# One transformer layer with latent attention, pooled mixing and gated embedding

A Trainium2 kernel in Tile, and a series of changes to it. Each change is traced through the code, then its result is given.

The kernel runs one layer over 1024 prompt tokens and 128 sample tokens, cut into `NT` = 3 blocks of `TB` = 384 columns. fp32 operands are split into a high and a low F32R part by `split`, and `mm3` adds three matmuls in PSUM to recover most of the precision. Phase 1 projects the input with weights streamed by `load_w`; row factors and latent factors run as generators, which `k.later` starts and each `k.tick()` moves on to the next `yield`. Later phases attend over the prompt and the cached samples and apply the output and embedding gates, passing data through DRAM scratch. Dependencies between engines are tracked per tile, and a tag with `bufs=n` has n slots that its tiles take in the order of their first writes.

## The inputs

The reference program's inputs, by name, type and shape:

~~~text
x_prompt: float32 [1, 1024, 2048]
x_sample: float32 [8, 16, 2048]
cache_ckv: float32 [1, 8, 1024, 256]
cache_krope: float32 [1, 8, 1024, 64]
state_pool: float32 [1, 8, 15, 1024]
p_prompt: float32 [1, 1, 1024, 256]
p_sample: float32 [1, 8, 16, 256]
norm_g: float32 [1, 2048]
w_in: float32 [1, 2048, 3904]
q_norm_g: float32 [1, 512]
w_uq: float32 [1, 512, 1536]
kv_norm_g: float32 [1, 256]
w_ukv: float32 [1, 256, 2048]
q_nope_g: float32 [1, 128]
q_rope_g: float32 [1, 64]
k_nope_g: float32 [1, 128]
k_rope_g: float32 [1, 64]
w_pool: float32 [1, 4, 256, 256]
pool_scale: float32 [1, 1024]
w_out: float32 [1, 2048, 2048]
ple_norm_g: float32 [1, 2048]
w_ple_gate: float32 [1, 2048, 2048]
b_ple_gate: float32 [1, 2048]
w_ple: float32 [1, 256, 2048]
~~~

## The kernel

This version passes the check below. Parts that the changes do not touch are left out, as marked.

~~~python
from contextlib import ExitStack
import concourse.bass as bass
from concourse import mybir
F32 = mybir.dt.float32
F32R = mybir.dt.float32r
I32 = mybir.dt.int32
AF = mybir.ActivationFunctionType
ALU = mybir.AluOpType
AX = mybir.AxisListType
PSUM = bass.MemoryType.PSUM
DRAM = bass.MemoryType.DRAM
D = 2048
SEQ = 1024
NB = 8
NS = 16
NTOK = SEQ + NB * NS
P = 128
KT = D // P
TB = 384
NT = NTOK // TB
HIST = 15
H = 8
DN = 128
DR = 64
QR = 512
KVR = 256
EPS = 1e-6
SCALE = (DN + DR) ** -0.5
NEG = -1e30
RSQRT_SEED = 1597463007.0
WKC = 4
GAINS = (("norm_g", KT), ("ple_norm_g", KT), ("q_norm_g", 4), ("kv_norm_g", 2), ("b_ple_gate", KT), ("pool_scale", 8),
         ("q_nope_g", 1), ("k_nope_g", 1))
class K:
    def __init__(self, tc, io):
        self.tc, self.nc, self.io = tc, tc.nc, io
        self.n = 0
        self.queue = []
    def later(self, gen):
        if next(gen, self) is not self:
            self.queue.append(gen)
    def tick(self):
        self.queue = [g for g in self.queue if next(g, self) is not self]
    def name(self, s):
        self.n += 1
        return f"{s}_{self.n}"
    def t(self, pool, shape, tag, dt=F32, **kw):
        return pool.tile(shape, dt, tag=tag, name=self.name(tag), **kw)
    def split(self, hi, lo, src, scale=None, eng=None):
        nc = self.nc
        eng = eng or nc.vector
        if scale is None:
            nc.scalar.activation(hi, src, AF.Copy)
            eng.tensor_tensor(lo, src, hi, ALU.subtract)
        else:
            nc.scalar.activation(hi, src, AF.Copy, scale=scale)
            eng.scalar_tensor_tensor(lo, src, scale, hi, ALU.mult, ALU.subtract)
    def mm3(self, out, sh, sl, mh, ml, start, stop):
        mm = self.nc.tensor.matmul
        mm(out, sh, mh, start=start, stop=False)
        mm(out, sl, mh, start=False, stop=False)
        self.last = mm(out, sh, ml, start=False, stop=stop)
    def rsqrt(self, pool, y, v, tag):
        ve = self.nc.vector
        shape = list(y.shape)
        a = self.t(pool, shape, tag + "a")
        ve.tensor_scalar(y.bitcast(I32), v.bitcast(I32), -0.5, RSQRT_SEED, ALU.mult, ALU.add)
        for _ in range(3):
            ve.tensor_tensor(a[:], y, y, ALU.mult)
            ve.scalar_tensor_tensor(a[:], a[:], -0.5, v, ALU.mult, ALU.mult)
            ve.scalar_tensor_tensor(y, a[:], 1.5, y, ALU.add, ALU.mult)
    def spread(self, pool, ps, out, r):
        nc = self.nc
        n = r.shape[1]
        rb = self.t(pool, [P, n, P], "sq")
        nc.vector.tensor_copy(rb[:], r[:].unsqueeze(2).to_broadcast([P, n, P]))
        for j in range(n):
            nc.tensor.transpose(ps[:, j * P:(j + 1) * P], rb[:, j, :], self.ident[:])
        nc.scalar.activation(out[:], ps[:, :n * P], AF.Copy)
def load_w(k, wp, src, chunks=range(KT // WKC), scales=None, bufs=5):
    nc = k.nc
    out = {}
    for c in chunks:
        raw = k.t(wp, [P, WKC, P], "wraw", bufs=3)
        nc.sync.dma_start(raw[:], src[:, c * WKC:(c + 1) * WKC, :])
        hi = k.t(wp, [P, WKC, P], "wh", F32R, bufs=bufs)
        lo = k.t(wp, [P, WKC, P], "wl", F32R, bufs=bufs)
        if scales is None:
            k.split(hi[:], lo[:], raw[:])
        else:
            for j in range(WKC):
                kt = c * WKC + j
                k.split(hi[:, j, :], lo[:, j, :], raw[:, j, :], scales[:, kt:kt + 1])
        out[c] = (hi, lo)
    return out
def project(k, ps, w, xh, xl, kts=range(KT)):
    for i, kt in enumerate(kts):
        hi, lo = w[kt // WKC]
        j = kt % WKC
        k.mm3(ps, hi[:, j, :], lo[:, j, :], xh[:, i, :], xl[:, i, :], i == 0, i == len(kts) - 1)
def phase1(k, sc):
    tc, nc, io = k.tc, k.nc, k.io
    es, left = ExitStack(), ExitStack()
    ap = [left.enter_context(tc.tile_pool(name="p1a", bufs=1, reuse_waits="tile")),
          es.enter_context(tc.tile_pool(name="p1b", bufs=1, side="right", reuse_waits="tile"))]
    wp = es.enter_context(tc.tile_pool(name="p1w", bufs=1, side="right", reuse_waits="tile"))
    rp = es.enter_context(tc.tile_pool(name="p1r", bufs=1, side="right", reuse_waits="tile"))
    mp = es.enter_context(tc.tile_pool(name="p1m", bufs=1, space=PSUM, reuse_waits="tile"))
    xh, xl = zip(*[[k.t(ap[t > 0], [P, KT, TB], f"A{t}{x}", F32R) for x in "hl"] for t in range(NT)])
    R = [k.t(rp, [P, TB], f"R{t}") for t in range(NT)]
    def mm_bank():
        return k.t(mp, [P, 512], "mm", bufs=4)
    def aux_bank():
        return k.t(mp, [P, 512], "aux", bufs=2)
    cts = [("ckv", 20), ("ckv", 21), ("kr", 0)] + [("cq", 16 + i) for i in range(4)]
    cts += [("gp", 8 + i) for i in range(8)] + [("u", i) for i in range(8)]
    def weights(kind, ct):
        if kind != "kr":
            return load_w(k, wp, io["w_in"][ct])
        out = []
        for c in range(KT // WKC):
            raw = k.t(wp, [P, WKC, DR], "wraw", bufs=3)
            nc.sync.dma_start(raw[:], io["w_kr"][:, c * WKC:(c + 1) * WKC, :])
            hl = k.t(wp, [P, WKC, P], "wh", F32R, bufs=5)
            k.split(hl[:, :, :DR], hl[:, :, DR:], raw[:])
            out.append(hl)
        return out
# ... lines 128 to 131 left out
    with tc.tile_pool(name="p1x", bufs=1, side="right", reuse_waits="tile") as xp:
        for t in range(NT):
            for a, b in ([(0, 1), (1, 2)] if t == 0 else [(0, 2)]) + [(j, j + 2) for j in range(2, KT, 2)]:
                raw = k.t(xp, [P, 2, TB], "xraw", bufs=8)
                nc.sync.dma_start(raw[:, :b - a, :], io["xT"][t][:, a:b, :])
                if t == 0 and a % WKC == 0:
                    w0.update(load_w(k, wp, io["w_in"][cts[0][1]], [a // WKC]))
                if t == 0 and a == 0:
                    consts(k)
                for i in range(a, b):
                    k.split(xh[t][:, i, :], xl[t][:, i, :], raw[:, i - a, :], k.norm_g[:, i:i + 1])
    nc.sync.dma_start(k.ident[:], io["ident"])
    stats = [(k.t(rp, [P, 3, 4], f"part{t}"), k.t(rp, [P, 3], f"ssq{t}"), k.t(rp, [P, 3], f"inv{t}")) for t in range(NT)]
    def row_factor(xp, t, j):
        part, v, r = stats[t]
        for i in range(4):
            raw = k.t(xp, [P, D // 4], "xnat", bufs=3)
            nc.scalar.dma_start(raw[:], io["xN"][3 * t + j][:, i * D // 4:(i + 1) * D // 4])
            nc.scalar.activation(raw[:], raw[:], AF.Square, accum_out=part[:, j, i:i + 1])
        if j == 2:
            nc.vector.tensor_reduce(v[:], part[:], AX.X, ALU.add)
            nc.vector.tensor_scalar(v[:], v[:], 1.0 / D, EPS, ALU.mult, ALU.add)
            k.rsqrt(xp, r[:], v[:], "rs")
            yield
            yield
            yield
            k.spread(xp, aux_bank(), R[t], r)
    def latent_factor(lp, kind, t, acc):
        yield
        yield
        a = aux_bank()
        for j in range(3):
            nc.tensor.matmul(a[:, j:j + 1], acc[:, j * P:(j + 1) * P], k.ones[:, :1], start=True, stop=True)
        r = stats[t][2]
        v = k.t(lp, [P, 3], "lv")
        s = k.t(lp, [P, 3], "ls")
        nc.vector.tensor_tensor(v[:], r[:], r[:], ALU.mult)
        nc.vector.scalar_tensor_tensor(v[:], a[:, :3], 1.0 / (KVR if kind == "ckv" else QR), v[:], ALU.mult, ALU.mult)
        nc.vector.tensor_scalar_add(v[:], v[:], EPS)
        k.rsqrt(lp, s[:], v[:], "lrs")
        nc.vector.tensor_tensor(s[:], s[:], r[:], ALU.mult)
        yield
        yield
        out = k.t(lp, [P, TB], "srow")
        k.spread(lp, aux_bank(), out, s)
        nc.sync.dma_start(sc["s_" + kind][t][:], out[:])
    def gated(pool, kind, n, t, w):
        ps = mm_bank()
        project(k, ps[:, :TB], w, xh[t], xl[t])
        k.tick()
        ev = k.t(pool, [P, TB], "ev", bufs=3)
        nc.vector.tensor_tensor(ev[:], ps[:, :TB], R[t][:], ALU.mult)
        nc.scalar.activation(ev[:], ev[:], AF.Silu)
        nc.sync.dma_start(sc[kind][t][:, n, :], ev[:])
    with tc.tile_pool(name="p1c", bufs=1, side="right", reuse_waits="tile") as lp:
        kc = k.t(lp, [P, 9, DR], "kc")
        ks = k.t(lp, [P, 9, DR], "ks")
        rope_tables(k, lp, kc, ks, io["k_rope_g2"], 1.0)
        acc = {}
        for i, (kind, ct) in enumerate(cts[:7]):
            w, wn = (w0 if i == 0 else wn), weights(*cts[i + 1])
            for t in range(NT):
                ps = mm_bank()
                if kind == "kr":
                    for kt in range(KT):
                        st = w[kt // WKC][:, kt % WKC, :]
                        nc.tensor.matmul(ps[:, :TB], st, xh[t][:, kt, :], start=kt == 0, stop=False)
                        nc.tensor.matmul(ps[:, :TB], st, xl[t][:, kt, :], start=False, stop=kt == KT - 1)
                    k.tick()
                    k.later(rope_key(k, lp, aux_bank, ps, R[t], kc, ks, t, sc))
                    continue
                project(k, ps[:, :TB], w, xh[t], xl[t])
                k.tick()
                for j in range(6 * i + 2 * t, min(6 * i + 2 * t + 2, 9)):
                    k.later(row_factor(lp, *divmod(j, 3)))
                first = ct in (20, 16)
                last = ct in (21, 19)
                n = ct - (20 if kind == "ckv" else 16)
                ev = k.t(lp, [P, TB], "ev", bufs=3)
                nc.scalar.activation(ev[:], ps[:, :TB], AF.Copy)
                nc.sync.dma_start(sc[kind][t][:, n, :], ev[:])
                if first:
                    acc[t] = k.t(lp, [P, TB], f"acc{t}")
                    nc.vector.tensor_tensor(acc[t][:], ev[:], ev[:], ALU.mult)
                else:
                    sq = k.t(lp, [P, TB], "sq")
                    nc.vector.tensor_tensor(sq[:], ev[:], ev[:], ALU.mult)
                    nc.vector.tensor_tensor(acc[t][:], acc[t][:], sq[:], ALU.add)
                if last:
                    k.later(latent_factor(lp, kind, t, acc[t]))
        for i in range(2):
            w, wn = wn, weights(*cts[8 + i])
            for t in range(NT):
                gated(lp, "gp", i, t, w)
    with tc.tile_pool(name="p1p", bufs=1, side="right", reuse_waits="tile") as pp:
        inv = k.t(pp, [P, 16], "inv")
        nc.sync.dma_start(inv[:], io["inv_cnt"])
        pool = Pool(k, pp, aux_bank, inv, sc)
        late = None
        for i, (kind, ct) in enumerate(cts[9:]):
            w, wn = wn, weights(*(cts[10 + i] if 10 + i < len(cts) else ("gm", 22)))
            for t in range(NT):
# ... lines 234 to 238 left out
                if late:
                    pool.mix(*late)
                    late = None
                if ct % 2 == 0 and t == 0:
                    pool.weights(ct // 2)
                pool.tile(ct, t, ps, R[t])
                late = (ct // 2, t) if ct % 2 else None
        w, wn = wn, weights("gm", 23)
        for t in range(NT):
            gated(pp, "gm", 0, t, w)
            if t == 0:
                pool.mix(*late)
    gp = es.enter_context(tc.tile_pool(name="p1g", bufs=1, side="right", reuse_waits="tile"))
    for i in range(1, 8):
# ... lines 253 to 259 left out
    yield
def rope_tables(k, pool, tcos, tsin, gain2, scale):
    nc, io = k.nc, k.io
    g = k.t(pool, [P, 2, DR], "ropeg")
    nc.sync.dma_start(g[:], gain2.partition_broadcast(P))
    nc.sync.dma_start(tcos[:], io["rope_cos"])
    nc.sync.dma_start(tsin[:], io["rope_sin"])
    for tab, i in ((tcos, 0), (tsin, 1)):
        gb = g[:, i:i + 1, :].to_broadcast([P, 9, DR])
        nc.vector.scalar_tensor_tensor(tab[:], tab[:], float(scale), gb, ALU.mult, ALU.mult)
def rotate(k, out, xn, tmp, c, s, eng):
    h = DR // 2
    eng.tensor_tensor(tmp[..., :h], xn[..., h:], s[..., :h], ALU.mult)
    eng.tensor_tensor(tmp[..., h:], xn[..., :h], s[..., h:], ALU.mult)
    eng.tensor_tensor(xn, xn, c, ALU.mult)
    eng.tensor_tensor(out, xn, tmp, ALU.add)
def rope_key(k, lp, aux_bank, ps, R, kc, ks, t, sc):
    nc = k.nc
    x = k.t(lp, [P, TB], "ev", bufs=3)
# ... lines 279 to 309 left out
class Pool:
    def __init__(self, k, pp, aux_bank, inv, sc):
        self.k, self.pp, self.aux, self.inv, self.sc = k, pp, aux_bank, inv, sc
        self.d = {}
        self.prev = None
    def weights(self, g):
        k, pp = self.k, self.pp
        raw = k.t(pp, [P, 2, 256], "pwraw")
        k.nc.sync.dma_start(raw[:], k.io["w_pool"][g])
        self.wh = k.t(pp, [P, 2, 256], "pwh", F32R)
        self.wl = k.t(pp, [P, 2, 256], "pwl", F32R)
        k.split(self.wh[:], self.wl[:], raw[:])
    def window(self, u, n, out, w, lead=()):
        k, pp, nc = self.k, self.pp, self.k.nc
        L = n + HIST
# ... lines 325 to 383 left out
def consts(k):
    nc, io, cp = k.nc, k.io, k.cp
    n = io["gains"].shape[1]
    g = k.t(cp, [P, n], "gains")
    nc.sync.dma_start(g[:], io["gains"])
    o = 0
    for nm, w in GAINS:
        setattr(k, nm, g[:, o:o + w])
        o += w
    k.ident = k.t(cp, [P, P], "ident")
class Embed:
    def __init__(self, k, es, sc, banks, bufs=2):
        self.k, self.sc, self.banks, self.bufs = k, sc, banks, bufs
        self.at = None
        self.pl = es.enter_context(k.tc.tile_pool(name="p5a", bufs=1, side="right", reuse_waits="tile"))
        self.pp = es.enter_context(k.tc.tile_pool(name="p5p", bufs=1, space=PSUM, reuse_waits="tile"))
    def block(self, t, cts=range(KT), bank=None):
        k, nc, io, pl = self.k, self.k.nc, self.k.io, self.pl
        if t != self.at:
# ... lines 403 to 421 left out
class Shared:
    def __init__(self, k):
        self.left = ExitStack()
        pl = self.left.enter_context(k.tc.tile_pool(name="mid", bufs=1, reuse_waits="tile"))
        self.wkh = k.t(pl, [P, 2, H * DN], "wkh", F32R)
        self.wkl = k.t(pl, [P, 2, H * DN], "wkl", F32R)
    def late(self, k, es):
        pr = es.enter_context(k.tc.tile_pool(name="midr", bufs=1, side="right", reuse_waits="tile"))
        NQ = H * NS
        self.qp = k.t(pr, [P, 2, NB, NQ], "qp")
        self.qr = k.t(pr, [P, NB, NQ], "qr")
        self.lnew = k.t(pr, [P, NB, NQ], "lnew")
        self.cnw = [k.t(pr, [P, KVR + 2], f"cnw{x}", F32R) for x in "hl"]
        for tl, v in zip(self.cnw, (1.0, 0.0)):
            k.nc.scalar.activation(tl[:, KVR:], k.ones[:, :2], AF.Copy, scale=v)
def phase2(k, sc, sh, fill):
    tc, nc, io = k.tc, k.nc, k.io
    NQ = H * NS
    es = ExitStack()
    pl = es.enter_context(tc.tile_pool(name="p2a", bufs=1, reuse_waits="tile"))
    def bank(tag):
        return k.t(pp, [P, 512], tag, bufs=5 if tag == "pb" else 2)
    def raw_w(shape, src):
        raw = k.t(pl, shape, "raw", bufs=2)
        nc.sync.dma_start(raw[:], src)
        return raw
# ... lines 448 to 464 left out
    def load_kv(c):
        sl = slice((c % 2) * 512, (c % 2 + 1) * 512)
        w = (wk, wv)[c // 2]
        k.split(w[0][:, :, sl], w[1][:, :, sl], raw_w([P, 2, 512], io["w_kv"][:, :, c * 512:(c + 1) * 512])[:])
# ... lines 469 to 490 left out
    def halves(x, r):
        for c in range(2):
            hs = slice(4 * c, 4 * c + 4)
            nc.vector.tensor_tensor(x[:, hs, :], x[:, hs, :], r[:, hs, :], ALU.mult)
    def keys(j):
        ch, cl, _ = ckv[j]
        kn = k.t(pw, [P, H, DN], "kn")
        vv = k.t(pw, [P, H, DN], "vv")
        for c in range(4):
            ps = bank("pb")
            w = (wk, wv)[c // 2]
            sl = slice((c % 2) * 512, (c % 2 + 1) * 512)
            for rt in range(2):
                k.mm3(ps[:], ch[:, rt, :], cl[:, rt, :], w[0][:, rt, sl], w[1][:, rt, sl], rt == 0, rt == 1)
            hs = slice(4 * (c % 2), 4 * (c % 2) + 4)
            src = ps[:].rearrange("p (h d) -> p h d", h=4)
            if c < 2:
                nc.scalar.activation(kn[:, hs, :], src, AF.Copy)
            else:
                nc.scalar.activation(vv[:, hs, :], src, AF.Copy)
        nc.sync.dma_start(sc["v"][:, :, j, :].rearrange("h p d -> p h d"), vv[:])
        r, = inv_norms(kn[:])
        halves(kn[:], r)
        return j, kn
    def keys_out(j, kn):
        kT = k.t(pw, [P, H, P], "T", bufs=2)
        for c in range(2):
            a = bank("pt")
            for i in range(4):
                nc.tensor.transpose(a[:, i * P:(i + 1) * P], kn[:, 4 * c + i, :], k.ident[:])
            nc.scalar.activation(kT[:, 4 * c:4 * c + 4, :], a[:].rearrange("p (h d) -> p h d", h=4), AF.Copy)
        nc.sync.dma_start(sc["kT"][:, :, j * P:(j + 1) * P].rearrange("h p q -> p h q"), kT[:])
    def queries(j):
        ch, cl, _ = cq[j]
        qn = k.t(pw, [P, H, DN + DR], "qn", bufs=2)
        for g in range(4):
            ps = bank("pb")
            for rt in range(4):
                k.mm3(ps[:, :TB], ch[:, rt, :], cl[:, rt, :], wq[g][0][:, rt, :], wq[g][1][:, rt, :], rt == 0, rt == 3)
            nc.scalar.activation(qn[:, 2 * g:2 * g + 2, :], ps[:, :TB].rearrange("p (h d) -> p h d", h=2), AF.Copy)
        r, rr = inv_norms(qn[:, :, :DN], qn[:, :, DN:])
        halves(qn[:, :, :DN], r)
        qr = k.t(pw, [P, H, DR], "qr", bufs=2)
        nc.vector.tensor_tensor(qr[:], qn[:, :, DN:], rr, ALU.mult)
        tmp = k.t(pw, [P, H, DR], "qtmp")
        rotate(k, qr[:], qr[:], tmp[:], qc[:, j:j + 1, :].to_broadcast([P, H, DR]),
               qs[:, j:j + 1, :].to_broadcast([P, H, DR]), nc.vector)
        return j, qn, qr
    def queries_out(j, qn):
        pos = slice(j * P, (j + 1) * P)
        qT = k.t(pw, [P, H, P], "T", bufs=2)
        for c in range(2):
            a = bank("pt")
            for i in range(4):
                nc.tensor.transpose(a[:, i * P:(i + 1) * P], qn[:, 4 * c + i, :DN], k.ident[:])
            nc.scalar.activation(qT[:, 4 * c:4 * c + 4, :], a[:].rearrange("p (h d) -> p h d", h=4), AF.Copy, scale=gqk[:])
        if j < 8:
            nc.sync.dma_start(sc["qT"][:, :, pos].rearrange("h p q -> p h q"), qT[:])
        return qT
    def rotary_out(j, qr):
        pos = slice(j * P, (j + 1) * P)
        rT = k.t(pw, [P, 4, P], "rT")
        a = bank("pt")
        for i in range(4):
            nc.tensor.transpose(a[:, i * P:(i + 1) * P], qr[:, 2 * i:2 * i + 2, :].rearrange("p h d -> p (h d)"), k.ident[:])
        nc.vector.tensor_copy(rT[:], a[:].rearrange("p (h d) -> p h d", h=4))
        nc.sync.dma_start(sc["qrT"][:, :, pos].rearrange("(a h) p q -> (h p) a q", h=2), rT[:])
    def hl(tag, shape, src):
        hi, lo = k.t(pw, shape, tag + "h", F32R), k.t(pw, shape, tag + "l", F32R)
        k.split(hi[:], lo[:], src)
        return hi, lo
    def latent_queries(g, q):
        w = hl("sw", [P, 4, KVR], raw_w([P, 4, KVR], io["w_kT"][:, 4 * g:4 * g + 4, :])[:])
        for rt in range(2):
            ps = k.t(pp, [P, 4, P], "pb", bufs=5)
            rs = slice(rt * P, (rt + 1) * P)
            for i in range(4):
                k.mm3(ps[:, i, :], w[0][:, i, rs], w[1][:, i, rs], q[0][:, i, :], q[1][:, i, :], True, True)
            for i in range(4):
                hs = slice((4 * g + i) * NS, (4 * g + i + 1) * NS)
                nc.vector.tensor_copy(sh.qp[:, rt, :, hs], ps[:, i, :].rearrange("p (b s) -> p b s", b=NB))
# ... lines 572 to 612 left out
    def rotary8():
        raw = k.t(pl, [P, H, P], "raw", bufs=2)
        for i in range(2):
            nc.sync.dma_start(raw[i * DR:(i + 1) * DR], sc["qrT"][:, :, SEQ:].rearrange("h p q -> p h q"))
        for h in range(H):
            nc.gpsimd.tensor_copy(sh.qr[:, :, h * NS:(h + 1) * NS], raw[:, h, :].rearrange("p (b s) -> p b s", b=NB))
    yield
    pp = es.enter_context(tc.tile_pool(name="p2p", bufs=1, space=PSUM, reuse_waits="tile"))
    pq = es.enter_context(tc.tile_pool(name="p2c", bufs=1, reuse_waits="tile"))
    pw = es.enter_context(tc.tile_pool(name="p2b", bufs=1, reuse_waits="tile"))
# ... lines 623 to 632 left out
    def key_steps(j):
        kp = keys(j)
        yield
        keys_out(*kp)
# ... lines 637 to 648 left out
    def run(gen):
        k.tick()
        k.later(gen)
# ... lines 652 to 676 left out
    def fill(t, cs):
        for c in cs:
            raw = k.t(pl, [P, TB], "mraw", bufs=6)
            nc.sync.dma_start(raw[:], sc["mixp"][t][:, c, :])
            k.split(mix[t][0][:, c, :], mix[t][1][:, c, :], raw[:], eng=(nc.gpsimd, nc.vector)[c % 2])
# ... lines 682 to 696 left out
def attend_prompt(k, sc):
    tc, nc, io = k.tc, k.nc, k.io
    es, left = ExitStack(), ExitStack()
    pl = left.enter_context(tc.tile_pool(name="p3a", bufs=1, reuse_waits="tile"))
    HW = 512
    krh = k.t(pl, [P, SEQ], "krh", F32R)
    krl = k.t(pl, [P, SEQ], "krl", F32R)
    def rope_keys():
        for t in range(NT):
            n = min(TB, SEQ - t * TB)
            raw = k.t(pl, [P, HW], "raw", bufs=4)
            nc.sync.dma_start(raw[:, :n], sc["krT2"][t][:, :n])
            sl = slice(t * TB, t * TB + n)
            k.split(krh[:, sl], krl[:, sl], raw[:, :n], eng=nc.gpsimd)
    def load(h, f):
        cols = slice(f * HW, (f + 1) * HW)
        eng = nc.gpsimd
        def pair(tag, src, shape):
            raw = k.t(pl, shape, "raw", bufs=4)
            nc.sync.dma_start(raw[:], src)
            hi = k.t(pl, shape, tag + "h", F32R, bufs=3)
            lo = k.t(pl, shape, tag + "l", F32R, bufs=3)
            k.split(hi[:], lo[:], raw[:], eng=eng)
            return hi, lo
# ... lines 721 to 730 left out
    class Head:
        def __init__(self, h, first):
            self.h = h
            self.parts = [first]
            self.pts = {}
            self.gate = k.t(wl, [P, SEQ], "gate")
            self.out = k.t(wl, [P, SEQ], "out")
            for t in range(NT):
                n = min(TB, SEQ - t * TB)
                nc.sync.dma_start(self.gate[:, t * TB:t * TB + n], sc["gm"][t][:, h, :n])
# ... lines 741 to 761 left out
        def turn(self, j, e):
            qq = slice((j % 2) * P, (j % 2 + 1) * P)
            for c in range(0, j + 1, 4):
# ... lines 765 to 769 left out
                for x in range(n):
                    nc.tensor.transpose(tp[:, x, :], e[:, (c + x) * P:(c + x + 1) * P], k.ident[:])
                nc.scalar.activation(pth[:, :n, qq], tp[:, :n, :], AF.Copy)
                nc.vector.tensor_tensor(ptl[:, :n, qq], tp[:, :n, :], pth[:, :n, qq], ALU.subtract)
        def values(self, i):
            o = k.t(pp, [P, 256], "o", bufs=1)
            last = 2 * i + 1
            for kt in range(last + 1):
                vh, vl = self.parts[kt // 4][3]
                pth, ptl = self.pts[i, kt // 4 * 4]
                qq = slice(P if kt == last else 0, 256)
                x = kt % 4
                k.mm3(o[:, qq], vh[:, x, :], vl[:, x, :], pth[:, x, qq], ptl[:, x, qq], kt == 0, kt == last)
            w = slice(i * 256, (i + 1) * 256)
            nc.vector.tensor_tensor(self.out[:, w], o[:], self.gate[:, w], ALU.mult)
# ... lines 785 to 789 left out
    rope_keys()
    yield
    wp = es.enter_context(tc.tile_pool(name="w", bufs=1, side="right", reuse_waits="tile"))
    fs = ExitStack()
    fp = fs.enter_context(tc.tile_pool(name="p3f", bufs=1, side="right", reuse_waits="tile"))
    pp = fs.enter_context(tc.tile_pool(name="p3p", bufs=1, space=PSUM, reuse_waits="tile"))
    wl = left.enter_context(tc.tile_pool(name="p3b", bufs=1, reuse_waits="tile"))
    fill, units, state = out_units(k, fp, pp, wp, sc)
    late = None
    for h in range(H):
        hd = Head(h, part)
        for j in range(8):
# ... lines 802 to 804 left out
            if late:
                late[0].values(late[1])
                late = None
            if j == 0:
                hd.parts.append(load(h, 1))
            if j == 4 and h + 1 < H:
                part = load(h + 1, 0)
            if j > (2 if h == 0 else 4 if h == H - 1 else 1):
                next(units, None)
            hd.turn(j, e)
            if j % 2:
                late = hd, j // 2
    late[0].values(late[1])
    left.close()
    yield wp
    state["last"] = True
    for _ in units:
        pass
    fs.close()
    yield
    es.close()
    yield
def blk(j):
    t, o = divmod(j, TB // P)
    return t, slice(o * P, (o + 1) * P)
def attend_samples(k, sc, sh, between, fill):
    tc, nc, io = k.tc, k.nc, k.io
    es = ExitStack()
    bp = es.enter_context(tc.tile_pool(name="p4w", bufs=1, side="right", reuse_waits="tile"))
    kp = tc.tile_pool(name="p4k", bufs=1, reuse_waits="tile")
    kb = kp.__enter__()
    pp = es.enter_context(tc.tile_pool(name="p4p", bufs=1, space=PSUM, reuse_waits="tile"))
    NQ = H * NS
    NK = 9
    HK = 4
    KW = 448
    wkh, wkl, qp, qr, lnew, cnw = sh.wkh, sh.wkl, sh.qp, sh.qr, sh.lnew, sh.cnw
    def heads(a):
        return a.rearrange("p (h s) -> p h s", s=NS)
    def queries(b):
        m = m3[b % 2]
        k.split(m[0][:, :, P:], m[1][:, :, P:], qp[:, :, b, :])
        qhl = k.t(kb, [P, 2 * NQ], "qhl", F32R, bufs=2)
        k.split(qhl[:, :NQ], qhl[:, NQ:], qr[:, b, :])
        return m, qhl
    def keys(b, f):
        cols = slice(f * HK * P, (f + 1) * HK * P)
        raw = k.t(kb, [P, 2, HK * P], "raw", bufs=2)
        nc.sync.dma_start(raw[:], io["cache_T"][b][:, :, cols])
        ch = k.t(kb, [P, 2, HK * P], "ch", F32R, bufs=3)
        cl = k.t(kb, [P, 2, HK * P], "cl", F32R, bufs=3)
        k.split(ch[:], cl[:], raw[:], eng=nc.gpsimd if b + f else nc.vector)
        kraw = k.t(kb, [P, HK * P], "kraw", bufs=2)
        for i in range(2):
            nc.sync.dma_start(kraw[i * DR:(i + 1) * DR, :], io["cache_krT"][b][:, cols])
        ks = k.t(kb, [P, HK * P], "ks", F32R, bufs=2)
        nc.scalar.activation(ks[:], kraw[:], AF.Copy)
        nc.vector.tensor_tensor(ks[DR:, :], kraw[DR:, :], ks[DR:, :], ALU.subtract)
        return ch, cl, ks
    def scores(b, f, l, q, ch, cl, ks):
        m, qhl = q
        v = k.t(kb, [P, HK, H], "v", bufs=2)
        ls = k.t(bp, [P, HK, 3 * NQ], "ls", bufs=2)
        for j in range(HK):
            c = slice(j * P, (j + 1) * P)
            ps = k.t(pp, [P, 3, 512], "k", bufs=2)
            for g in range(3):
                n = KW if g < 2 else P + NQ
                for rt in range(2):
                    if g < 2:
                        mh, ml = wkh[:, rt, g * KW:(g + 1) * KW], wkl[:, rt, g * KW:(g + 1) * KW]
                    else:
                        mh, ml = m[0][:, rt, :], m[1][:, rt, :]
                    k.mm3(ps[:, g, :n], ch[:, rt, c], cl[:, rt, c], mh, ml, rt == 0, rt == 1)
            sh.last = nc.tensor.matmul(ps[:, 2, 2 * P:], ks[:, c], qhl[:], start=True, stop=True)
            sq = k.t(kb, [P, H * DN], "sq", bufs=2)
            nc.scalar.activation(sq[:, :2 * KW].rearrange("p (g c) -> p g c", g=2), ps[:, :2, :KW], AF.Square)
            nc.scalar.activation(sq[:, 2 * KW:], ps[:, 2, :P], AF.Square)
            nc.vector.tensor_reduce(v[:, j, :], sq[:].rearrange("p (h d) -> p h d", h=H), AX.X, ALU.add)
            nc.scalar.activation(ls[:, j, :], ps[:, 2, P:], AF.Copy)
        r = k.t(kb, [P, HK, H], "r", bufs=2)
        nc.vector.tensor_scalar(v[:], v[:], 1.0 / DN, EPS, ALU.mult, ALU.add)
        k.rsqrt(kb, r[:], v[:], "rs")
        for j in range(HK):
            nc.vector.tensor_tensor(heads(l[:, f * HK + j, :]), heads(ls[:, j, :NQ]),
                                    r[:, j, :].unsqueeze(2).to_broadcast([P, H, NS]), ALU.mult)
        lv = l[:, f * HK:(f + 1) * HK, :]
        eng = nc.vector if b == NB - 1 and f else nc.gpsimd
        eng.tensor_tensor(lv, lv, ls[:, :, NQ:2 * NQ], ALU.add)
        eng.tensor_tensor(lv, lv, ls[:, :, 2 * NQ:], ALU.add)
    def weigh(b, l):
        ns = []
        for f in range(2):
            raw = k.t(bp, [P, HK, KVR], "raw", bufs=2)
            nc.sync.dma_start(raw[:], io["cache_n"][b][:, f * HK:(f + 1) * HK, :])
            n = cn[(2 * b + f) % 3]
            k.split(n[0][:, :, :KVR], n[1][:, :, :KVR], raw[:], eng=nc.gpsimd)
            ns.append(n)
        mx = k.t(bp, [P, NQ], "mx")
        nc.vector.tensor_reduce(mx[:], l[:].rearrange("p k q -> p q k"), AX.X, ALU.max)
        a = k.t(pp, [P, P], "aux")
        nc.tensor.transpose(a[:], mx[:], k.ident[:])
        m = k.t(bp, [P, 1], "m")
        nc.vector.tensor_reduce(m[:], a[:], AX.X, ALU.max)
        mb = k.t(bp, [P, P], "mb")
        nc.vector.tensor_copy(mb[:], m[:].to_broadcast([P, P]))
        a = k.t(pp, [P, 1, P], "aux")
        nc.tensor.transpose(a[:, 0, :], mb[:], k.ident[:])
        eh = k.t(bp, [P, NK, NQ], "eh", F32R)
        el = k.t(bp, [P, NK, NQ], "el", F32R)
        for c in range(0, NK, 3):
            lc = l[:, c:c + 3, :]
            nc.vector.tensor_tensor(lc, lc, a[:].to_broadcast([P, 3, NQ]), ALU.subtract)
            nc.scalar.activation(lc, lc, AF.Exp)
            k.split(eh[:, c:c + 3, :], el[:, c:c + 3, :], lc)
        o = k.t(pp, [P, KVR + 2], "aux")
        for j in range(NK):
            mh, ml = [x[:, j % HK, :] for x in ns[j // HK]] if j < 8 else [x[:] for x in cnw]
            k.mm3(o[:], eh[:, j, :], el[:, j, :], mh, ml, j == 0, j == NK - 1)
        rs = k.t(bp, [P, 1], "rsum")
        nc.vector.reciprocal(rs[:], o[:, KVR:KVR + 1])
        on = k.t(bp, [P, KVR], "on")
        nc.vector.tensor_scalar_mul(on[:], o[:, :KVR], rs[:])
        a = k.t(pp, [P, 2, P], "aux")
        for rt in range(2):
            nc.tensor.transpose(a[:, rt, :], on[:, rt * P:(rt + 1) * P], k.ident[:])
        for rt in range(2):
            nc.vector.tensor_copy(pv[:, rt, :, b, :], heads(a[:, rt, :]))
    first = keys(0, 0)
    pv = k.t(bp, [P, 2, H, NB, NS], "pv")
    m3 = [[k.t(kb, [P, 2, P + NQ], f"m3{x}{i}", F32R) for x in "hl"] for i in range(2)]
    for i in range(2):
        nc.vector.tensor_copy(m3[i][0][:, :, :P], wkh[:, :, 2 * KW:])
        nc.vector.tensor_copy(m3[i][1][:, :, :P], wkl[:, :, 2 * KW:])
    cn = [[k.t(bp, [P, HK, KVR + 2], f"cn{x}{i}", F32R) for x in "hl"] for i in range(3)]
    for pair in cn:
        for tl, v in zip(pair, (1.0, 0.0)):
            nc.scalar.activation(tl[:, :, KVR:], k.ones[:, :2 * HK].rearrange("p (a b) -> p a b", b=2), AF.Copy, scale=v)
    pend = None
    for b in range(NB):
        q = queries(b)
        l = k.t(bp, [P, NK, NQ], "l", bufs=2)
        for f in range(2):
            scores(b, f, l, q, *(keys(b, f) if b + f else first))
            if f == 0 and pend:
                weigh(*pend)
        between(b)
        nc.gpsimd.tensor_copy(l[:, 8, :], lnew[:, b, :])
        pend = (b, l)
    kp.__exit__(None, None, None)
    yield
    weigh(*pend)
    with tc.issue_after(sh.last.ins):
        fill(lambda: k.t(pp, [P, 3, 512], "k", bufs=2)[:, 0, :])
    gate = k.t(bp, [P, H, P], "gate")
    nc.sync.dma_start(gate[:], sc["gm"][NT - 1][:, :, TB - P:])
    for g in range(4):
        raw = k.t(bp, [P, 2, 2 * DN], "raw", bufs=2)
        nc.sync.dma_start(raw[:], io["w_kv"][:, :, 1024 + g * 256:1280 + g * 256])
        wvh = k.t(bp, [P, 2, 2 * DN], "wvh", F32R, bufs=3)
        wvl = k.t(bp, [P, 2, 2 * DN], "wvl", F32R, bufs=3)
        k.split(wvh[:], wvl[:], raw[:])
        ps = k.t(pp, [P, 3, 512], "k", bufs=2)[:, 0, :2 * P].rearrange("p (a q) -> p a q", a=2)
        for i in range(2):
# ... lines 969 to 971 left out
            pl_ = k.t(bp, [P, 2, NB * NS], "pl", F32R, bufs=2)
            k.split(ph[:], pl_[:], pv[:, :, h, :, :].rearrange("p r b s -> p r (b s)"))
            for rt in range(2):
                k.mm3(ps[:, i, :], wvh[:, rt, hs], wvl[:, rt, hs], ph[:, rt, :], pl_[:, rt, :], rt == 0, rt == 1)
# ... lines 976 to 978 left out
    es.close()
    yield
def phase5(k, sc, wp):
    tc, nc, io = k.tc, k.nc, k.io
    es = ExitStack()
    ep = es.enter_context(tc.tile_pool(name="p6e", bufs=1, reuse_waits="tile"))
    ms = ExitStack()
    mp = ms.enter_context(tc.tile_pool(name="p6m", bufs=1, reuse_waits="tile"))
    def bank():
        return k.t(pp, [P, 512], "mm", bufs=7)
    def ev():
        return k.t(ep, [P, TB], "ev", bufs=5)
    def block(pool, t, tag, n):
        return k.t(pool, [P, n, TB], f"{tag}{t}h", F32R), k.t(pool, [P, n, TB], f"{tag}{t}l", F32R)
    def fill(b, c, src):
        raw = ev()
        nc.sync.dma_start(raw[:], src)
        k.split(b[0][:, c, :], b[1][:, c, :], raw[:])
    mix = [block(mp, t, "M", KT // 2) for t in range(NT)]
    for t in range(NT):
        for c in range(KT // 2):
            fill(mix[t], c, sc["mixm"][t][:, c, :])
    yield
    pp = es.enter_context(tc.tile_pool(name="p6p", bufs=1, space=PSUM, reuse_waits="tile"))
    ap = es.enter_context(tc.tile_pool(name="p6a", bufs=1, side="right", reuse_waits="tile"))
    res = [block(ap, t, "A", KT) for t in range(NT - 1)]
    acc = [k.t(ep, [P, TB], f"R{t}") for t in range(NT)]
    half = range(KT // 2, KT)
    def w_out(ct):
        return load_w(k, wp, io["w_out"][ct], (2, 3), bufs=4)
    def w_gate(ct):
        return load_w(k, wp, io["w_ple_gate"][ct], scales=k.ple_norm_g, bufs=4)
    w = w_out(0)
    for ct in range(KT):
        wn = w_out(ct + 1) if ct + 1 < KT else None
        for t in range(NT):
            ps = bank()
            project(k, ps[:, :TB], w, *mix[t], half)
            h = ev()
            nc.sync.dma_start(h[:], sc["hp"][t][:, ct, :])
            nc.vector.tensor_tensor(h[:], ps[:, :TB], h[:], ALU.add)
            if t < NT - 1:
                k.split(res[t][0][:, ct, :], res[t][1][:, ct, :], h[:])
            else:
                nc.sync.dma_start(sc["h"][:, ct, :], h[:])
            if ct == 0:
                nc.scalar.activation(acc[t][:], h[:], AF.Square)
            else:
                sq = k.t(ep, [P, TB], "sq")
                nc.scalar.activation(sq[:], h[:], AF.Square)
                nc.gpsimd.tensor_tensor(acc[t][:], acc[t][:], sq[:], ALU.add)
        w = wn
    ms.close()
    w = w_gate(0)
    lp = es.enter_context(tc.tile_pool(name="p6l", bufs=1, reuse_waits="tile"))
    res.append(block(lp, NT - 1, "A", KT))
    for c in range(KT):
        fill(res[-1], c, sc["h"][:, c, :])
    R = acc
    for t in range(NT):
        a = k.t(pp, [P, 512], "aux")
        for j in range(3):
            nc.tensor.matmul(a[:, j:j + 1], acc[t][:, j * P:(j + 1) * P], k.ones[:, :1], start=True, stop=True)
        v = k.t(ep, [P, 3], "v", bufs=2)
        r = k.t(ep, [P, 3], "r", bufs=2)
        nc.vector.tensor_scalar(v[:], a[:, :3], 1.0 / D, EPS, ALU.mult, ALU.add)
        k.rsqrt(ep, r[:], v[:], "rs")
        k.spread(ep, k.t(pp, [P, 512], "aux"), R[t], r)
    for ct in range(KT):
        wn = w_gate(ct + 1) if ct + 1 < KT else None
        for t in range(NT):
            hi, lo = res[t]
            ps = bank()
            project(k, ps[:, :TB], w, hi, lo)
            e, g = ev(), ev()
            nc.sync.dma_start(e[:], sc["ple"][t][:, ct, :])
            h = ev()
            nc.gpsimd.tensor_tensor(h[:], hi[:, ct, :], lo[:, ct, :], ALU.add)
            nc.vector.tensor_tensor(g[:], ps[:, :TB], R[t][:], ALU.mult)
            nc.scalar.activation(g[:], g[:], AF.Sigmoid, bias=k.b_ple_gate[:, ct:ct + 1])
            nc.vector.tensor_tensor(g[:], g[:], e[:], ALU.mult)
            nc.vector.tensor_tensor(g[:], g[:], h[:], ALU.add)
            nc.sync.dma_start(io["yT"][ct][:, t, :], g[:])
        w = wn
    es.close()
    yield
def scratch(dp, k):
    sc = {}
    for n, w in (("ckv", 2), ("cq", 4), ("gp", 8), ("gm", 8), ("mixp", 8), ("mixm", 8), ("hp", KT), ("ple", KT)):
        sc[n] = [k.t(dp, [P, w, TB], f"{n}{t}") for t in range(NT)]
    for n in ("s_ckv", "s_cq", "krT2"):
        sc[n] = [k.t(dp, [P, TB], f"{n}{t}") for t in range(NT)]
    sc["h"] = k.t(dp, [P, KT, TB], "h2")
    sc["kT"] = k.t(dp, [H, DN, SEQ], "kT")
    sc["v"] = k.t(dp, [H, P, 8, DN], "v")
    sc["qT"] = k.t(dp, [H, DN, SEQ], "qT")
    sc["qrT"] = k.t(dp, [H, DR, NTOK], "qrT")
    return sc
def layer(tc, io):
    k = K(tc, io)
    with tc.tile_pool(name="dram", bufs=1, space=DRAM) as dp, tc.tile_pool(name="const", bufs=1) as cp:
# ... lines 1080 to 1093 left out
            def between(b):
                if b == 0:
                    embed.block(1, range(8, 16))
# ... lines 1097 to 1102 left out
        wp = next(prompt)
        last = phase5(k, sc, wp)
        next(last)
        next(prompt)
        next(last)
        next(prompt)
def layouts(np, i):
    c = np.ascontiguousarray
    o = {}
    x = np.concatenate([i["x_prompt"].reshape(SEQ, D), i["x_sample"].reshape(NB * NS, D)])
    o["xT"] = c(x.reshape(NT, TB, KT, P).transpose(0, 3, 2, 1))
    o["xN"] = c(x.reshape(9, P, D))
    p = np.concatenate([i["p_prompt"].reshape(SEQ, 256), i["p_sample"].reshape(NB * NS, 256)])
    o["pT"] = c(p.reshape(NT, TB, 2, P).transpose(0, 3, 2, 1))
    w = i["w_in"][0]
    kr = 2048 + QR + KVR
    wn = np.concatenate([w[:, :kr], w[:, kr + DR:]], axis=1)
    def tiles(a):
        r, n = a.shape
        return c(a.reshape(r // P, P, n // P, P).transpose(2, 1, 0, 3))
    def cols(a):
        return c(a.reshape(-1, P).T)
    o["w_in"] = tiles(wn)
# ... lines 1126 to 1142 left out
    pos = np.concatenate([np.arange(SEQ), np.tile(np.arange(1024, 1024 + NS), NB)]).astype(np.float32)
# ... lines 1144 to 1148 left out
    o["inv_cnt"] = np.tile(np.float32(1) / np.arange(1, 17, dtype=np.float32), (P, 1))
# ... lines 1150 to 1152 left out
_OUTS = {"yT": (KT, P, NT, TB), "ckvT": (NT, P, 2, TB), "krope": (P, 9, DR), "npool": (8, P, 9, HIST)}
def results(np, r):
    c = np.ascontiguousarray
    y = r["yT"].transpose(2, 3, 0, 1).reshape(NTOK, D)
    ckv = r["ckvT"].transpose(0, 3, 2, 1).reshape(NTOK, KVR)
    kr = r["krope"].transpose(1, 0, 2).reshape(NTOK, DR)
    pool = r["npool"].transpose(2, 3, 0, 1).reshape(9, HIST, 8 * P)
    return (c(y[:SEQ].reshape(1, SEQ, D)), c(y[SEQ:].reshape(NB, NS, D)),
            c(ckv[:SEQ].reshape(1, 1, SEQ, KVR)), c(kr[:SEQ].reshape(1, 1, SEQ, DR)), c(pool[:1].reshape(1, 1, HIST, 8 * P)),
            c(ckv[SEQ:].reshape(1, NB, NS, KVR)), c(kr[SEQ:].reshape(1, NB, NS, DR)),
            c(pool[1:].reshape(1, NB, HIST, 8 * P)))
def kernel(**inputs):
# ... lines 1165 to 1170 left out
    io = {n: nc.dram_tensor(n, a.shape, F32, kind="ExternalInput").ap() for n, a in arrays.items()}
    for n, s in _OUTS.items():
        io[n] = nc.dram_tensor(n, s, F32, kind="ExternalOutput").ap()
# ... lines 1174 to 1178 left out
~~~

## The check

Each version is built for the chip and then run in the instruction-level simulator with its race detector on. The run must end, and the outputs must be finite and agree with the reference within bounds. A version can fail by a data race (a PSUM bank conflict among them), a semaphore race, a deadlock, NaN or inf, wrong values, a read of memory that it has not written, or a refusal by the build. The simulator fills memory that was never written with NaN and refuses most reads of bytes that still belong to an earlier tile. Tile gives a tile its slot at its first write; tiles of one tag take their slots in the order in which the code first writes them, while other ready work may be reordered; a deadlock over slots is found when the kernel is built.

## Change 1, to the kernel above

~~~diff
--- before.py
+++ after.py
@@ -36,6 +36,7 @@
         self.tc, self.nc, self.io = tc, tc.nc, io
         self.n = 0
         self.queue = []
+        self.wide = 1
     def later(self, gen):
         if next(gen, self) is not self:
             self.queue.append(gen)
@@ -69,11 +70,14 @@
             ve.tensor_tensor(a[:], y, y, ALU.mult)
             ve.scalar_tensor_tensor(a[:], a[:], -0.5, v, ALU.mult, ALU.mult)
             ve.scalar_tensor_tensor(y, a[:], 1.5, y, ALU.add, ALU.mult)
-    def spread(self, pool, ps, out, r):
+    def widen(self, pool, r):
+        n = r.shape[1]
+        rb = self.t(pool, [P, n, P], "sq", bufs=self.wide)
+        self.nc.vector.tensor_copy(rb[:], r[:].unsqueeze(2).to_broadcast([P, n, P]))
+        return rb
+    def spread(self, ps, out, rb):
         nc = self.nc
-        n = r.shape[1]
-        rb = self.t(pool, [P, n, P], "sq")
-        nc.vector.tensor_copy(rb[:], r[:].unsqueeze(2).to_broadcast([P, n, P]))
+        n = rb.shape[1]
         for j in range(n):
             nc.tensor.transpose(ps[:, j * P:(j + 1) * P], rb[:, j, :], self.ident[:])
         nc.scalar.activation(out[:], ps[:, :n * P], AF.Copy)
@@ -152,10 +156,10 @@
             nc.vector.tensor_reduce(v[:], part[:], AX.X, ALU.add)
             nc.vector.tensor_scalar(v[:], v[:], 1.0 / D, EPS, ALU.mult, ALU.add)
             k.rsqrt(xp, r[:], v[:], "rs")
-            yield
-            yield
-            yield
-            k.spread(xp, aux_bank(), R[t], r)
+            rb = k.widen(xp, r)
+            for _ in range(4):
+                yield
+            k.spread(aux_bank(), R[t], rb)
     def latent_factor(lp, kind, t, acc):
         yield
         yield
@@ -170,10 +174,12 @@
         nc.vector.tensor_scalar_add(v[:], v[:], EPS)
         k.rsqrt(lp, s[:], v[:], "lrs")
         nc.vector.tensor_tensor(s[:], s[:], r[:], ALU.mult)
+        rb = k.widen(lp, s)
+        yield
         yield
         yield
         out = k.t(lp, [P, TB], "srow")
-        k.spread(lp, aux_bank(), out, s)
+        k.spread(aux_bank(), out, rb)
         nc.sync.dma_start(sc["s_" + kind][t][:], out[:])
     def gated(pool, kind, n, t, w):
         ps = mm_bank()
@@ -849,14 +855,15 @@
         return m, qhl
     def keys(b, f):
         cols = slice(f * HK * P, (f + 1) * HK * P)
+        eng = nc.sync if b + f else nc.gpsimd
         raw = k.t(kb, [P, 2, HK * P], "raw", bufs=2)
-        nc.sync.dma_start(raw[:], io["cache_T"][b][:, :, cols])
+        eng.dma_start(raw[:], io["cache_T"][b][:, :, cols])
         ch = k.t(kb, [P, 2, HK * P], "ch", F32R, bufs=3)
         cl = k.t(kb, [P, 2, HK * P], "cl", F32R, bufs=3)
         k.split(ch[:], cl[:], raw[:], eng=nc.gpsimd if b + f else nc.vector)
         kraw = k.t(kb, [P, HK * P], "kraw", bufs=2)
         for i in range(2):
-            nc.sync.dma_start(kraw[i * DR:(i + 1) * DR, :], io["cache_krT"][b][:, cols])
+            eng.dma_start(kraw[i * DR:(i + 1) * DR, :], io["cache_krT"][b][:, cols])
         ks = k.t(kb, [P, HK * P], "ks", F32R, bufs=2)
         nc.scalar.activation(ks[:], kraw[:], AF.Copy)
         nc.vector.tensor_tensor(ks[DR:, :], kraw[DR:, :], ks[DR:, :], ALU.subtract)
@@ -1043,7 +1050,7 @@
         r = k.t(ep, [P, 3], "r", bufs=2)
         nc.vector.tensor_scalar(v[:], a[:, :3], 1.0 / D, EPS, ALU.mult, ALU.add)
         k.rsqrt(ep, r[:], v[:], "rs")
-        k.spread(ep, k.t(pp, [P, 512], "aux"), R[t], r)
+        k.spread(k.t(pp, [P, 512], "aux"), R[t], k.widen(ep, r))
     for ct in range(KT):
         wn = w_gate(ct + 1) if ct + 1 < KT else None
         for t in range(NT):
~~~

The change splits `spread` into `widen`, which now runs before the yields, and `spread`, adds one yield to each factor, and issues the first `keys` loads from gpsimd. Two things are to be checked: whether the one "sq" slot in `p1c` passes between `rb` and the `sq` squares without a cycle through the "aux" order, and whether each `R[t]` is written before `rope_key` reads it.

Each step (i, t) of the `p1c` loop reaches `k.tick()` before any `k.later`. `row_factor` for `R[0]` fills its `rb` at (0,1), and four yields put its `spread` in the tick of (1,2). For `R[1]`, `rb` is filled at (0,2) and read by the `spread` in the tick of (2,0). The next "sq" tile is the square at (1,0), so with one slot it waits for that second `spread`.

The tick of (1,2) takes an "aux" bank for `R[0]`, then one for `latent_factor` of t = 0, whose matmuls read `acc[0]`. The tick of (2,0) takes the third, for `R[1]`. `acc[0]` needs the square of (1,0); the square needs the slot of `R[1]`'s `rb`; that `rb` is freed by transposes into the third bank; the third bank cannot be written before the second. The circle closes before the second or the third bank has taken an "aux" slot.

`R[t]` is written in the ticks of (1,2), (2,0) and (2,2), each ahead of its `rope_key`, so the code order is right. The `spread` for `R[1]` never runs, though, and the three "ev" tiles of i = 1 stay held, so `x` in `rope_key` gets no slot.

Verdict: it deadlocks.

Result: the version deadlocked.

~~~text
DeadlockException: Deadlock detected!
Tile ev_205_960 (needed by I-961, InstTensorTensor from kernel.py::285) is waiting for a slot of tag 'ev' of pool 'p1c' (bufs=3); all of that tag's slots are held by ev_166_704, ev_175_786, ev_184_869.
Tile sq_167_707 (needed by I-708, InstTensorTensor from kernel.py::224) is waiting for a slot of tag 'sq' of pool 'p1c' (bufs=1); all of that tag's slots are held by sq_146_604.
Tile lv_201_941 (needed by I-943, InstTensorTensor from kernel.py::172) is waiting for a slot of tag 'lv' of pool 'p1c' (bufs=1); all of that tag's slots are held by lv_180_850.
Tile wh_238_1141 (needed by I-1143, InstActivation from kernel.py::54) is waiting for a slot of tag 'wh' of pool 'p1w' (bufs=5); all of that tag's slots are held by wh_187_877, wh_190_883, wh_193_889, wh_196_895, wh_235_1135.
[cut]
~~~

## Change 2, to the kernel above

~~~diff
--- before.py
+++ after.py
@@ -36,6 +36,7 @@
         self.tc, self.nc, self.io = tc, tc.nc, io
         self.n = 0
         self.queue = []
+        self.wide = 1
     def later(self, gen):
         if next(gen, self) is not self:
             self.queue.append(gen)
@@ -69,11 +70,14 @@
             ve.tensor_tensor(a[:], y, y, ALU.mult)
             ve.scalar_tensor_tensor(a[:], a[:], -0.5, v, ALU.mult, ALU.mult)
             ve.scalar_tensor_tensor(y, a[:], 1.5, y, ALU.add, ALU.mult)
-    def spread(self, pool, ps, out, r):
+    def widen(self, pool, r):
+        n = r.shape[1]
+        rb = self.t(pool, [P, n, P], "sq", bufs=self.wide)
+        self.nc.vector.tensor_copy(rb[:], r[:].unsqueeze(2).to_broadcast([P, n, P]))
+        return rb
+    def spread(self, ps, out, rb):
         nc = self.nc
-        n = r.shape[1]
-        rb = self.t(pool, [P, n, P], "sq")
-        nc.vector.tensor_copy(rb[:], r[:].unsqueeze(2).to_broadcast([P, n, P]))
+        n = rb.shape[1]
         for j in range(n):
             nc.tensor.transpose(ps[:, j * P:(j + 1) * P], rb[:, j, :], self.ident[:])
         nc.scalar.activation(out[:], ps[:, :n * P], AF.Copy)
@@ -145,17 +149,17 @@
     def row_factor(xp, t, j):
         part, v, r = stats[t]
         for i in range(4):
-            raw = k.t(xp, [P, D // 4], "xnat", bufs=3)
+            raw = k.t(xp, [P, D // 4], "xnat", bufs=2)
             nc.scalar.dma_start(raw[:], io["xN"][3 * t + j][:, i * D // 4:(i + 1) * D // 4])
             nc.scalar.activation(raw[:], raw[:], AF.Square, accum_out=part[:, j, i:i + 1])
         if j == 2:
             nc.vector.tensor_reduce(v[:], part[:], AX.X, ALU.add)
             nc.vector.tensor_scalar(v[:], v[:], 1.0 / D, EPS, ALU.mult, ALU.add)
             k.rsqrt(xp, r[:], v[:], "rs")
-            yield
-            yield
-            yield
-            k.spread(xp, aux_bank(), R[t], r)
+            rb = k.widen(xp, r)
+            for _ in range(4):
+                yield
+            k.spread(aux_bank(), R[t], rb)
     def latent_factor(lp, kind, t, acc):
         yield
         yield
@@ -170,10 +174,12 @@
         nc.vector.tensor_scalar_add(v[:], v[:], EPS)
         k.rsqrt(lp, s[:], v[:], "lrs")
         nc.vector.tensor_tensor(s[:], s[:], r[:], ALU.mult)
+        rb = k.widen(lp, s)
+        yield
         yield
         yield
         out = k.t(lp, [P, TB], "srow")
-        k.spread(lp, aux_bank(), out, s)
+        k.spread(aux_bank(), out, rb)
         nc.sync.dma_start(sc["s_" + kind][t][:], out[:])
     def gated(pool, kind, n, t, w):
         ps = mm_bank()
@@ -849,14 +855,15 @@
         return m, qhl
     def keys(b, f):
         cols = slice(f * HK * P, (f + 1) * HK * P)
+        eng = nc.sync if b + f else nc.gpsimd
         raw = k.t(kb, [P, 2, HK * P], "raw", bufs=2)
-        nc.sync.dma_start(raw[:], io["cache_T"][b][:, :, cols])
+        eng.dma_start(raw[:], io["cache_T"][b][:, :, cols])
         ch = k.t(kb, [P, 2, HK * P], "ch", F32R, bufs=3)
         cl = k.t(kb, [P, 2, HK * P], "cl", F32R, bufs=3)
         k.split(ch[:], cl[:], raw[:], eng=nc.gpsimd if b + f else nc.vector)
         kraw = k.t(kb, [P, HK * P], "kraw", bufs=2)
         for i in range(2):
-            nc.sync.dma_start(kraw[i * DR:(i + 1) * DR, :], io["cache_krT"][b][:, cols])
+            eng.dma_start(kraw[i * DR:(i + 1) * DR, :], io["cache_krT"][b][:, cols])
         ks = k.t(kb, [P, HK * P], "ks", F32R, bufs=2)
         nc.scalar.activation(ks[:], kraw[:], AF.Copy)
         nc.vector.tensor_tensor(ks[DR:, :], kraw[DR:, :], ks[DR:, :], ALU.subtract)
@@ -1043,7 +1050,7 @@
         r = k.t(ep, [P, 3], "r", bufs=2)
         nc.vector.tensor_scalar(v[:], a[:, :3], 1.0 / D, EPS, ALU.mult, ALU.add)
         k.rsqrt(ep, r[:], v[:], "rs")
-        k.spread(ep, k.t(pp, [P, 512], "aux"), R[t], r)
+        k.spread(k.t(pp, [P, 512], "aux"), R[t], k.widen(ep, r))
     for ct in range(KT):
         wn = w_gate(ct + 1) if ct + 1 < KT else None
         for t in range(NT):
~~~

The change moves the broadcast into `widen` ahead of the yields, adds a yield, cuts "xnat" to two buffers and issues the first `keys` loads from gpsimd. Two things are to be checked: whether two "xnat" slots suffice for the loads and squares of `row_factor`, and whether each `rb` held across yields in the one "sq" slot is released without waiting on a later `sq` or "aux" tile.

`row_factor` allocates four "xnat" tiles per call, 36 over nine calls. Each is written by one `nc.scalar.dma_start` and then squared in place by one activation, whose sum goes to its own column of `part` in another pool. With two slots, the third load waits for the first square, which needs its own load and no later tile. Two slots therefore suffice.

The "sq" slot in `p1c` is single. In code order its tiles are `rb` for `R[0]` at (i, t) = (0,1), `rb` for `R[1]` at (0,2), then the square `sq` at (1,0). Four yields place the two `spread` calls in the ticks of (1,2) and (2,0). Between them, in the tick of (1,2), `latent_factor` for t = 0 takes an "aux" bank for matmuls on `acc[0]`.

The first `rb` is released. The second then holds the slot, so the square of (1,0) waits, and the add that completes `acc[0]` waits on it. The latent matmuls wait on `acc[0]`, so their bank stays unwritten. The bank of `R[1]`'s `spread` comes after it in "aux" order, so the transposes that would release the second `rb` cannot start. The wait is circular and the build finds a deadlock.

Verdict: it deadlocks.

Result: the version deadlocked.

~~~text
DeadlockException: Deadlock detected!
Tile ev_205_960 (needed by I-961, InstTensorTensor from kernel.py::285) is waiting for a slot of tag 'ev' of pool 'p1c' (bufs=3); all of that tag's slots are held by ev_166_704, ev_175_786, ev_184_869.
Tile wh_238_1141 (needed by I-1143, InstActivation from kernel.py::54) is waiting for a slot of tag 'wh' of pool 'p1w' (bufs=5); all of that tag's slots are held by wh_187_877, wh_190_883, wh_193_889, wh_196_895, wh_235_1135.
Tile wraw_273_1387 (needed by I-1388, InstDMACopy from kernel.py::89) is waiting for a slot of tag 'wraw' of pool 'p1w' (bufs=3); all of that tag's slots are held by wraw_237_1139, wraw_240_1145, wraw_243_1151.
[cut]
~~~

## Change 3, to the kernel above

This one passes the check and is taken as given; later changes start from it.

~~~diff
--- before.py
+++ after.py
@@ -69,11 +69,14 @@
             ve.tensor_tensor(a[:], y, y, ALU.mult)
             ve.scalar_tensor_tensor(a[:], a[:], -0.5, v, ALU.mult, ALU.mult)
             ve.scalar_tensor_tensor(y, a[:], 1.5, y, ALU.add, ALU.mult)
-    def spread(self, pool, ps, out, r):
+    def widen(self, pool, r, bufs=1):
+        n = r.shape[1]
+        rb = self.t(pool, [P, n, P], "wide", bufs=bufs)
+        self.nc.vector.tensor_copy(rb[:], r[:].unsqueeze(2).to_broadcast([P, n, P]))
+        return rb
+    def spread(self, ps, out, rb):
         nc = self.nc
-        n = r.shape[1]
-        rb = self.t(pool, [P, n, P], "sq")
-        nc.vector.tensor_copy(rb[:], r[:].unsqueeze(2).to_broadcast([P, n, P]))
+        n = rb.shape[1]
         for j in range(n):
             nc.tensor.transpose(ps[:, j * P:(j + 1) * P], rb[:, j, :], self.ident[:])
         nc.scalar.activation(out[:], ps[:, :n * P], AF.Copy)
@@ -145,17 +148,17 @@
     def row_factor(xp, t, j):
         part, v, r = stats[t]
         for i in range(4):
-            raw = k.t(xp, [P, D // 4], "xnat", bufs=3)
+            raw = k.t(xp, [P, D // 4], "xnat", bufs=2)
             nc.scalar.dma_start(raw[:], io["xN"][3 * t + j][:, i * D // 4:(i + 1) * D // 4])
             nc.scalar.activation(raw[:], raw[:], AF.Square, accum_out=part[:, j, i:i + 1])
         if j == 2:
             nc.vector.tensor_reduce(v[:], part[:], AX.X, ALU.add)
             nc.vector.tensor_scalar(v[:], v[:], 1.0 / D, EPS, ALU.mult, ALU.add)
             k.rsqrt(xp, r[:], v[:], "rs")
-            yield
-            yield
-            yield
-            k.spread(xp, aux_bank(), R[t], r)
+            rb = k.widen(xp, r, 3)
+            for _ in range(4):
+                yield
+            k.spread(aux_bank(), R[t], rb)
     def latent_factor(lp, kind, t, acc):
         yield
         yield
@@ -170,10 +173,12 @@
         nc.vector.tensor_scalar_add(v[:], v[:], EPS)
         k.rsqrt(lp, s[:], v[:], "lrs")
         nc.vector.tensor_tensor(s[:], s[:], r[:], ALU.mult)
+        rb = k.widen(lp, s, 3)
+        yield
         yield
         yield
         out = k.t(lp, [P, TB], "srow")
-        k.spread(lp, aux_bank(), out, s)
+        k.spread(aux_bank(), out, rb)
         nc.sync.dma_start(sc["s_" + kind][t][:], out[:])
     def gated(pool, kind, n, t, w):
         ps = mm_bank()
@@ -849,14 +854,15 @@
         return m, qhl
     def keys(b, f):
         cols = slice(f * HK * P, (f + 1) * HK * P)
+        eng = nc.sync if b + f else nc.gpsimd
         raw = k.t(kb, [P, 2, HK * P], "raw", bufs=2)
-        nc.sync.dma_start(raw[:], io["cache_T"][b][:, :, cols])
+        eng.dma_start(raw[:], io["cache_T"][b][:, :, cols])
         ch = k.t(kb, [P, 2, HK * P], "ch", F32R, bufs=3)
         cl = k.t(kb, [P, 2, HK * P], "cl", F32R, bufs=3)
         k.split(ch[:], cl[:], raw[:], eng=nc.gpsimd if b + f else nc.vector)
         kraw = k.t(kb, [P, HK * P], "kraw", bufs=2)
         for i in range(2):
-            nc.sync.dma_start(kraw[i * DR:(i + 1) * DR, :], io["cache_krT"][b][:, cols])
+            eng.dma_start(kraw[i * DR:(i + 1) * DR, :], io["cache_krT"][b][:, cols])
         ks = k.t(kb, [P, HK * P], "ks", F32R, bufs=2)
         nc.scalar.activation(ks[:], kraw[:], AF.Copy)
         nc.vector.tensor_tensor(ks[DR:, :], kraw[DR:, :], ks[DR:, :], ALU.subtract)
@@ -1043,7 +1049,7 @@
         r = k.t(ep, [P, 3], "r", bufs=2)
         nc.vector.tensor_scalar(v[:], a[:, :3], 1.0 / D, EPS, ALU.mult, ALU.add)
         k.rsqrt(ep, r[:], v[:], "rs")
-        k.spread(ep, k.t(pp, [P, 512], "aux"), R[t], r)
+        k.spread(k.t(pp, [P, 512], "aux"), R[t], k.widen(ep, r))
     for ct in range(KT):
         wn = w_gate(ct + 1) if ct + 1 < KT else None
         for t in range(NT):
~~~

## Change 4, on top of change 3

~~~diff
--- before.py
+++ after.py
@@ -36,6 +36,7 @@
         self.tc, self.nc, self.io = tc, tc.nc, io
         self.n = 0
         self.queue = []
+        self.wide = 1
     def later(self, gen):
         if next(gen, self) is not self:
             self.queue.append(gen)
@@ -148,14 +149,14 @@
     def row_factor(xp, t, j):
         part, v, r = stats[t]
         for i in range(4):
-            raw = k.t(xp, [P, D // 4], "xnat", bufs=2)
+            raw = k.t(xp, [P, D // 4], "xnat", bufs=3)
             nc.scalar.dma_start(raw[:], io["xN"][3 * t + j][:, i * D // 4:(i + 1) * D // 4])
             nc.scalar.activation(raw[:], raw[:], AF.Square, accum_out=part[:, j, i:i + 1])
         if j == 2:
             nc.vector.tensor_reduce(v[:], part[:], AX.X, ALU.add)
             nc.vector.tensor_scalar(v[:], v[:], 1.0 / D, EPS, ALU.mult, ALU.add)
             k.rsqrt(xp, r[:], v[:], "rs")
-            rb = k.widen(xp, r, 3)
+            rb = k.widen(xp, r)
             for _ in range(4):
                 yield
             k.spread(aux_bank(), R[t], rb)
@@ -173,7 +174,7 @@
         nc.vector.tensor_scalar_add(v[:], v[:], EPS)
         k.rsqrt(lp, s[:], v[:], "lrs")
         nc.vector.tensor_tensor(s[:], s[:], r[:], ALU.mult)
-        rb = k.widen(lp, s, 3)
+        rb = k.widen(lp, s)
         yield
         yield
         yield
~~~

The change returns "xnat" to three buffers, gives `rb` in `row_factor` and `latent_factor` a single "wide" buffer instead of three, and adds the field `self.wide`. Two things are to be checked: whether each `spread` can free the "wide" slot without depending on work behind the next `widen`, and whether the two "aux" slots, taken in code order, never wait on an `rb` still lacking its slot.

In code order `widen` runs at these steps (i, t) of the `p1c` loop: `row_factor` for `R[0]` at (0,1), `R[1]` at (0,2), `R[2]` at (1,1), then `latent_factor` t = 0 in the tick of (1,2). The matching `spread` calls fall in the ticks of (1,2), (2,0), (2,2) and (2,2). Squares keep their own tag "sq", so `acc[0]` completes, and the slot passes from `R[0]` to `R[1]` to `R[2]`. The fourth `rb`, the latent one, then waits until the `spread` for `R[2]` has read the third.

In the tick of (2,2), `self.queue` holds `latent_factor` t = 0, queued at (1,0), ahead of the `row_factor` for `R[2]`, queued at (1,1). So the latent `spread` takes its "aux" bank first, and its first write transposes the latent `rb`. That `rb` has no slot while `R[2]`'s `rb` holds the only one. `R[2]`'s transposes would free it, but their bank must be written after the latent bank.

Each waits for the other. Behind them, the latent `s` keeps the one "ls" slot because `widen` has not read it, so the next `latent_factor` stops in `rsqrt` and keeps "lv" as well. The build finds the deadlock.

Verdict: it deadlocks.

Result: the version deadlocked.

~~~text
DeadlockException: Deadlock detected!
Tile ls_202_942 (needed by I-947, InstTensorScalarPtr from kernel.py::68) is waiting for a slot of tag 'ls' of pool 'p1c' (bufs=1); all of that tag's slots are held by ls_181_851.
Tile wide_183_867 (needed by I-868, InstTensorCopy from kernel.py::76) is waiting for a slot of tag 'wide' of pool 'p1c' (bufs=1); all of that tag's slots are held by wide_174_784.
Tile lv_208_999 (needed by I-1001, InstTensorTensor from kernel.py::172) is waiting for a slot of tag 'lv' of pool 'p1c' (bufs=1); all of that tag's slots are held by lv_201_941.
Tile mm_285_1411 (needed by I-1412, InstMatmult from kernel.py::61) is waiting for a slot of tag 'mm' of pool 'p1m' (bufs=4); all of that tag's slots are held by mm_221_1053, mm_246_1157, mm_261_1258, mm_268_1326.
[cut]
~~~
